# First full version of the hybrid SSD / sparse-attention gated block: streamed split-precision GEMMs, unchunked SSD decay, top-64 mask attention, gated merge and final norm

A Trainium2 kernel in Tile, reviewed for correctness before it was run.

## The reference

~~~python
import jax, jax.numpy as jnp
from jax import lax
import numpy as np
D_MODEL = 2048
BATCH = 1
SEQ = 256
DEPTH = 1
CHUNK = 64
EPS = 1e-6
SSM_D_INNER = 2048
SSM_HEAD_DIM = 64
SSM_HEADS = SSM_D_INNER // SSM_HEAD_DIM
SSM_GROUPS = 4
SSM_HEADS_PER_GROUP = SSM_HEADS // SSM_GROUPS
SSM_STATE = 128
SSM_CONV = 4
SSD_CHUNK = 64
SSM_CONV_DIM = SSM_D_INNER + 2 * SSM_GROUPS * SSM_STATE
ATTN_HEADS = 16
ATTN_HEAD_DIM = 128
ATTN_D = ATTN_HEADS * ATTN_HEAD_DIM
IDX_HEADS = 16
IDX_HEAD_DIM = 64
TOPK_MAX = 256
ATTN_SCALE = ATTN_HEAD_DIM ** -0.5
IDX_SCALE = (IDX_HEAD_DIM ** -0.5) * (IDX_HEADS ** -0.5)
N_BRANCHES = 2
IN_SPLITS = (
    SSM_D_INNER,
    SSM_CONV_DIM,
    SSM_HEADS,
    ATTN_D,
    ATTN_D,
    ATTN_D,
    ATTN_D,
    IDX_HEADS * IDX_HEAD_DIM,
    IDX_HEAD_DIM,
    IDX_HEADS,
    N_BRANCHES * D_MODEL,
)
D_IN = sum(IN_SPLITS)
BRANCH_IN = SSM_D_INNER + ATTN_D
kernel_name = "hybrid_ssd_dsa_gated_block"
def rmsnorm(x, g):
    xf = x.astype(jnp.float32)
    y = xf * lax.rsqrt(jnp.mean(xf * xf, axis=-1, keepdims=True) + EPS)
    return (y * g.astype(jnp.float32)).astype(x.dtype)
def causal_dwconv(u, w, b):
    L = u.shape[1]
    up = jnp.pad(u, ((0, 0), (SSM_CONV - 1, 0), (0, 0)))
    out = up[:, 0:L] * w[0]
    for k in range(1, SSM_CONV):
        out = out + up[:, k:k + L] * w[k]
    return out + b
def ssd_scan(xh, dt, a_neg, bm, cm):
    bsz, L = xh.shape[:2]
    nc = L // SSD_CHUNK
    def to_chunks(t):
        return jnp.moveaxis(t.reshape(bsz, nc, SSD_CHUNK, *t.shape[2:]), 1, 0)
    tri = jnp.tril(jnp.ones((SSD_CHUNK, SSD_CHUNK), dtype=bool))[None, :, :, None, None]
    def step(h, inp):
        xc, dtc, bc, cc = inp
        acum = jnp.cumsum(dtc * a_neg, axis=1)
        diff = acum[:, :, None] - acum[:, None, :]
        decay = jnp.exp(jnp.where(tri, diff, -jnp.inf))
        cb = jnp.einsum('btgn,bsgn->btsg', cc, bc)
        y_diag = jnp.einsum('btsg,btsgi,bsgi,bsgip->btgip', cb, decay, dtc, xc)
        y_off = jnp.einsum('btgn,bgipn,btgi->btgip', cc, h, jnp.exp(acum))
        a_last = acum[:, -1]
        w_s = jnp.exp(a_last[:, None] - acum) * dtc
        h_new = jnp.exp(a_last)[..., None, None] * h + jnp.einsum('bsgn,bsgi,bsgip->bgipn', bc, w_s, xc)
        return h_new, y_diag + y_off
    h0 = jnp.zeros((bsz, SSM_GROUPS, SSM_HEADS_PER_GROUP, SSM_HEAD_DIM, SSM_STATE), jnp.float32)
    _, ys = lax.scan(step, h0, (to_chunks(xh), to_chunks(dt), to_chunks(bm), to_chunks(cm)))
    return jnp.moveaxis(ys, 0, 1).reshape(bsz, L, SSM_GROUPS, SSM_HEADS_PER_GROUP, SSM_HEAD_DIM)
def ssd_branch(z, xbc_raw, dt_raw, conv_w, conv_b, dt_bias, a_log, d_skip, gn_m):
    bsz, L = z.shape[:2]
    xbc = jax.nn.silu(causal_dwconv(xbc_raw, conv_w, conv_b)).astype(jnp.float32)
    gn = SSM_GROUPS * SSM_STATE
    xs = xbc[..., :SSM_D_INNER]
    bm = xbc[..., SSM_D_INNER:SSM_D_INNER + gn].reshape(bsz, L, SSM_GROUPS, SSM_STATE)
    cm = xbc[..., SSM_D_INNER + gn:].reshape(bsz, L, SSM_GROUPS, SSM_STATE)
    xh = xs.reshape(bsz, L, SSM_GROUPS, SSM_HEADS_PER_GROUP, SSM_HEAD_DIM)
    dt = jax.nn.softplus(dt_raw.astype(jnp.float32) + dt_bias.astype(jnp.float32))
    dt = dt.reshape(bsz, L, SSM_GROUPS, SSM_HEADS_PER_GROUP)
    a_neg = -jnp.exp(a_log.astype(jnp.float32)).reshape(SSM_GROUPS, SSM_HEADS_PER_GROUP)
    y = ssd_scan(xh, dt, a_neg, bm, cm)
    y = y + d_skip.astype(jnp.float32).reshape(SSM_GROUPS, SSM_HEADS_PER_GROUP)[:, :, None] * xh
    y = y.reshape(bsz, L, SSM_D_INNER) * jax.nn.silu(z.astype(jnp.float32))
    yg = y.reshape(bsz, L, SSM_GROUPS, -1)
    yg = yg * lax.rsqrt(jnp.mean(yg * yg, axis=-1, keepdims=True) + EPS)
    y = yg.reshape(bsz, L, SSM_D_INNER) * gn_m.astype(jnp.float32)
    return y.astype(z.dtype)
def dsa_branch(q, k, v, gate, q_idx, k_idx, w_idx):
    bsz, L = q.shape[:2]
    nq = L // CHUNK
    topk = min(TOPK_MAX, L // 4)
    key_pos = jnp.arange(L)
    def to_chunks(t):
        return jnp.moveaxis(t.reshape(bsz, nq, CHUNK, *t.shape[2:]), 1, 0)
    qh = q.reshape(bsz, L, ATTN_HEADS, ATTN_HEAD_DIM)
    qi = q_idx.reshape(bsz, L, IDX_HEADS, IDX_HEAD_DIM)
    def block(inp):
        c, qb, qib, wb = inp
        s = jnp.einsum('bthd,bsd->bths', qib, k_idx, preferred_element_type=jnp.float32)
        score = jnp.einsum('bths,bth->bts', jax.nn.relu(s), wb.astype(jnp.float32)) * IDX_SCALE
        visible = key_pos < (c + 1) * CHUNK
        score = jnp.where(visible[None, None, :], score, -jnp.inf)
        top_val, top_idx = lax.top_k(score, topk)
        valid = jnp.isfinite(top_val)
        kg = jax.vmap(lambda kb, ib: kb[ib])(k, top_idx)
        vg = jax.vmap(lambda vb, ib: vb[ib])(v, top_idx)
        kg = kg.reshape(bsz, CHUNK, topk, ATTN_HEADS, ATTN_HEAD_DIM)
        vg = vg.reshape(bsz, CHUNK, topk, ATTN_HEADS, ATTN_HEAD_DIM)
        logits = jnp.einsum('bthd,btkhd->bthk', qb, kg, preferred_element_type=jnp.float32) * ATTN_SCALE
        logits = jnp.where(valid[:, :, None, :], logits, -jnp.inf)
        p = jax.nn.softmax(logits, axis=-1)
        return jnp.einsum('bthk,btkhd->bthd', p.astype(vg.dtype), vg)
    outs = lax.map(block, (jnp.arange(nq), to_chunks(qh), to_chunks(qi), to_chunks(w_idx)))
    o = jnp.moveaxis(outs, 0, 1).reshape(bsz, L, ATTN_D)
    return o * jax.nn.silu(gate)
def setup_inputs(seed: int = 0) -> dict:
    key = jax.random.key(seed)
    ks = jax.random.split(key, 14)
    f32 = jnp.float32
    x = jax.random.normal(ks[0], (BATCH, SEQ, D_MODEL), f32)
    w_in = jax.random.normal(ks[1], (DEPTH, D_MODEL, D_IN), f32) * D_MODEL ** -0.5
    conv_w = jax.random.normal(ks[2], (DEPTH, SSM_CONV, SSM_CONV_DIM), f32) * SSM_CONV ** -0.5
    conv_b = jax.random.normal(ks[3], (DEPTH, SSM_CONV_DIM), f32) * 0.02
    dt0 = jnp.exp(jax.random.uniform(ks[4], (DEPTH, SSM_HEADS), f32, np.log(1e-3), np.log(1e-1)))
    dt_bias = dt0 + jnp.log(-jnp.expm1(-dt0))
    a_log = jnp.log(jax.random.uniform(ks[5], (DEPTH, SSM_HEADS), f32, 1.0, 16.0))
    d_skip = 1.0 + 0.1 * jax.random.normal(ks[6], (DEPTH, SSM_HEADS), f32)
    gn_m = 1.0 + 0.02 * jax.random.normal(ks[7], (DEPTH, SSM_D_INNER), f32)
    gate_bias = 0.02 * jax.random.normal(ks[8], (DEPTH, N_BRANCHES * D_MODEL), f32)
    w_branch = jax.random.normal(ks[9], (DEPTH, BRANCH_IN, D_MODEL), f32) * (BRANCH_IN // N_BRANCHES) ** -0.5
    w_out = jax.random.normal(ks[10], (DEPTH, D_MODEL, D_MODEL), f32) * D_MODEL ** -0.5
    norm_in = 1.0 + 0.02 * jax.random.normal(ks[11], (DEPTH, D_MODEL), f32)
    norm_final = 1.0 + 0.02 * jax.random.normal(ks[12], (D_MODEL,), f32)
    return {"x": x, "w_in": w_in, "conv_w": conv_w, "conv_b": conv_b, "dt_bias": dt_bias,
            "a_log": a_log, "d_skip": d_skip, "gn_m": gn_m, "gate_bias": gate_bias,
            "w_branch": w_branch, "w_out": w_out, "norm_in": norm_in, "norm_final": norm_final}
def reference(x, w_in, conv_w, conv_b, dt_bias, a_log, d_skip, gn_m, gate_bias,
              w_branch, w_out, norm_in, norm_final):
    offsets = list(np.cumsum(IN_SPLITS)[:-1])
    for i in range(DEPTH):
        h = rmsnorm(x, norm_in[i])
        proj = jnp.einsum('bld,de->ble', h, w_in[i])
        (z, xbc_raw, dt_raw, q, k, v, gate_a, q_idx, k_idx, w_idx, gates) = jnp.split(proj, offsets, axis=-1)
        y_m = ssd_branch(z, xbc_raw, dt_raw, conv_w[i], conv_b[i], dt_bias[i], a_log[i], d_skip[i], gn_m[i])
        y_a = dsa_branch(q, k, v, gate_a, q_idx, k_idx, w_idx)
        o_m = jnp.einsum('ble,ed->bld', y_m, w_branch[i, :SSM_D_INNER])
        o_a = jnp.einsum('ble,ed->bld', y_a, w_branch[i, SSM_D_INNER:])
        g = jax.nn.sigmoid(gates + gate_bias[i])
        merged = g[..., :D_MODEL] * o_m + g[..., D_MODEL:] * o_a
        x = x + jnp.einsum('bld,de->ble', merged, w_out[i])
    return rmsnorm(x, norm_final)
_drawn_inputs = setup_inputs
def setup_inputs(seed=0):
    import zlib
    import numpy as np
    out = dict(_drawn_inputs(seed))
    spreads = {}
    factors = {'conv_b': 13.696,
     'gn_m': 85.09,
     'gate_bias': 8.0,
     'norm_in': 3.484,
     'norm_final': 24.634,
     'd_skip': 49.142}
    for name, (base, spread) in spreads.items():
        noise = np.random.default_rng([zlib.crc32(name.encode()), seed]).standard_normal(out[name].shape)
        drawn = base * np.exp(spread * noise) if base else spread * noise
        out[name] = __import__('jax').numpy.asarray(drawn.astype(out[name].dtype))
    for name, factor in factors.items():
        out[name] = (out[name] * factor).astype(out[name].dtype)
    return out
~~~

## The kernel

A first version; none has passed the check yet.

The kernel computes the whole block on one core. It streams 192 packed weight chunks and splits each fp32 operand into an fp32r high and low part, so three fast matmuls give close to fp32 accuracy. The chunked SSD scan is rewritten as one masked decay matrix per head over 256 tokens. Top-k gather is replaced by an additive mask built with eight rounds of max-8 and match-replace. RMSNorm is factored out as a per-token scale applied after each projection.

~~~python
import numpy as np
from contextlib import ExitStack
import concourse.bacc as bacc
import concourse.bass as bass
import concourse.tile as tile
from concourse import mybir
from concourse.bass_utils import run_bass_kernel_spmd
from concourse.masks import make_identity
from concourse._compat import with_exitstack
F32 = mybir.dt.float32
F32R = mybir.dt.float32r
AF = mybir.ActivationFunctionType
ALU = mybir.AluOpType
PSUM = bass.MemoryType.PSUM
DRAM = bass.MemoryType.DRAM
P = 128
T = 256
D = 2048
KB = 16
EPS = 1e-6
BIG = 3.0e38
TAKEN = -3.4e38
FMAX = 3.4028234663852886e38
ATT_SCALE = 128.0 ** -0.5
Z0, XS0, B0, C0, DT0 = 0, 2048, 4096, 4608, 5120
Q0, K0, V0, G0, QI0, KI0, WI0, GM0, GA0 = 5152, 7200, 9248, 11296, 13344, 14368, 14432, 14448, 16496
PN, PCW, PCB, PGN, PGB, PDT, PAL = 0, 16, 112, 136, 152, 184, 185
NPAR = 186
def unit_list():
    us = []
    for g in range(4):
        us.append(("T", "in", 0, (B0 + 128 * g, C0 + 128 * g)))
        for a in range(2):
            c = XS0 + 512 * g + 256 * a
            us.append(("T", "in", 0, (c, c + 128)))
        us.append(("N", "in", 0, Z0 + 512 * g))
    for j in range(4):
        us.append(("T", "in", 0, (QI0 + 256 * j, QI0 + 256 * j + 128)))
    for j in range(8):
        us.append(("T", "in", 0, (GM0 + 256 * j, GM0 + 256 * j + 128)))
        us.append(("T", "br", 0, (256 * j, 256 * j + 128)))
    for j in range(4):
        us.append(("N", "in", 0, V0 + 512 * j))
    for j in range(8):
        for c in (K0, Q0, G0):
            us.append(("T", "in", 0, (c + 256 * j, c + 256 * j + 128)))
    for j in range(8):
        us.append(("T", "in", 0, (GA0 + 256 * j, GA0 + 256 * j + 128)))
    for j in range(8):
        us.append(("T", "br", D, (256 * j, 256 * j + 128)))
    for j in range(4):
        us.append(("N", "out", 0, 512 * j))
    return us
UNITS = unit_list()
NCHUNK = sum(2 if u[0] == "T" else 4 for u in UNITS)
@with_exitstack
def block_kernel(ctx, tc, W, w0, xT, xn, par, dsk, nf, out):
    nc = tc.nc
    mm = nc.tensor.matmul
    const = ctx.enter_context(tc.tile_pool(name="const", bufs=1))
    acts = ctx.enter_context(tc.tile_pool(name="acts", bufs=1))
    wraw = ctx.enter_context(tc.tile_pool(name="wraw", bufs=3))
    whi = ctx.enter_context(tc.tile_pool(name="whi", bufs=3))
    wlo = ctx.enter_context(tc.tile_pool(name="wlo", bufs=3))
    dram = ctx.enter_context(tc.tile_pool(name="dram", bufs=1, space=DRAM))
    pacc = ctx.enter_context(tc.tile_pool(name="pacc", bufs=3, space=PSUM))
    paux = ctx.enter_context(tc.tile_pool(name="paux", bufs=5, space=PSUM))
    def acc_tile(name):
        return pacc.tile([P, 2, T], F32, tag="acc", name=name)
    def aux_tile(shape, name):
        return paux.tile(shape, F32, tag="aux", name=name)
    state = {"unit": 0, "chunk": 0}
    def split(raw, n, shape):
        hi = whi.tile([P, 2048], F32R, tag="hi", name="hi")
        lo = wlo.tile([P, 2048], F32R, tag="lo", name="lo")
        nc.scalar.activation(hi[:, :n], raw[:, :n], AF.Copy)
        nc.vector.tensor_sub(lo[:, :n], raw[:, :n], hi[:, :n].bitcast(F32))
        return hi, lo
    def next_chunk():
        i = state["chunk"]
        state["chunk"] += 1
        raw = wraw.tile([P, 2048], F32, tag="raw", name="raw")
        nc.sync.dma_start(raw, W[i])
        return split(raw, 2048, None)
    def gemm_t(ah, al):
        assert UNITS[state["unit"]][0] == "T"
        state["unit"] += 1
        acc = acc_tile("acc_t")
        for half in range(2):
            hi, lo = next_chunk()
            hv = hi.rearrange("p (k b c) -> p k b c", k=8, b=2)
            lv = lo.rearrange("p (k b c) -> p k b c", k=8, b=2)
            for k in range(8):
                kk = half * 8 + k
                for cb in range(2):
                    first = kk == 0 and cb == 0
                    last = kk == KB - 1
                    mm(acc[:, cb, :], hv[:, k, cb], ah[:, kk, :], start=first, stop=False,
                       skip_group_check=True)
                    mm(acc[:, cb, :], hv[:, k, cb], al[:, kk, :], start=False, stop=False,
                       skip_group_check=True)
                    mm(acc[:, cb, :], lv[:, k, cb], ah[:, kk, :], start=False, stop=last,
                       skip_group_check=True)
        return acc
    def gemm_n(ah, al):
        assert UNITS[state["unit"]][0] == "N"
        state["unit"] += 1
        acc = [pacc.tile([P, 512], F32, tag="acc", name=f"acc_n{tb}") for tb in range(2)]
        for q in range(4):
            hi, lo = next_chunk()
            hv = hi.rearrange("p (k c) -> p k c", k=4)
            lv = lo.rearrange("p (k c) -> p k c", k=4)
            for k in range(4):
                kk = q * 4 + k
                for tb in range(2):
                    ts = slice(tb * P, tb * P + P)
                    mm(acc[tb], ah[:, kk, ts], hv[:, k, :], start=kk == 0, stop=False)
                    mm(acc[tb], al[:, kk, ts], hv[:, k, :], start=False, stop=False)
                    mm(acc[tb], ah[:, kk, ts], lv[:, k, :], start=False, stop=kk == KB - 1)
        return acc
    part = const.tile([P, NPAR], F32, name="part")
    nc.scalar.dma_start(part, par)
    xh = acts.tile([P, KB, T], F32R, name="xh")
    xl = acts.tile([P, KB, T], F32R, name="xl")
    w0h = []
    ssum = const.tile([P, T], F32, name="ssum")
    ones = const.tile([P, P], F32, name="ones")
    nc.gpsimd.memset(ones, 1.0)
    mhalf = const.tile([P, T], F32, name="mhalf")
    nc.gpsimd.memset(mhalf, -0.5)
    ident = const.tile([P, P], F32, name="ident")
    make_identity(nc, ident)
    with tc.tile_pool(name="xin", bufs=1) as xin:
        xraw = xin.tile([P, KB, T], F32, name="xraw")
        sq = xin.tile([P, KB, T], F32, name="sq")
        w0r = xin.tile([P, KB, 112], F32, name="w0r")
        xTv = xT.rearrange("p (k t) -> p k t", t=T)
        w0v = w0.rearrange("p (k c) -> p k c", c=112)
        w0hi = xin.tile([P, KB, 112], F32R, name="w0hi")
        w0lo = xin.tile([P, KB, 112], F32R, name="w0lo")
        for q in range(4):
            ks = slice(4 * q, 4 * q + 4)
            nc.sync.dma_start(xraw[:, ks, :], xTv[:, ks, :])
            nc.sync.dma_start(w0r[:, ks, :], w0v[:, ks, :])
            for k in range(4 * q, 4 * q + 4):
                nc.scalar.activation(xh[:, k, :], xraw[:, k, :], AF.Copy, scale=part[:, PN + k:PN + k + 1])
                nc.vector.scalar_tensor_tensor(xl[:, k, :], xraw[:, k, :], part[:, PN + k:PN + k + 1],
                                               xh[:, k, :].bitcast(F32), ALU.mult, ALU.subtract)
            nc.vector.tensor_copy(w0hi[:, ks, :], w0r[:, ks, :])
            nc.vector.tensor_sub(w0lo[:, ks, :], w0r[:, ks, :], w0hi[:, ks, :].bitcast(F32))
            nc.scalar.activation(sq[:, ks, :], xraw[:, ks, :], AF.Square)
        acc0 = aux_tile([P, T], "acc0")
        for k in range(KB):
            mm(acc0[:112], w0hi[:, k, :], xh[:, k, :], start=k == 0, stop=False)
            mm(acc0[:112], w0hi[:, k, :], xl[:, k, :], start=False, stop=False)
            mm(acc0[:112], w0lo[:, k, :], xh[:, k, :], start=False, stop=k == KB - 1)
        for n in (8, 4, 2):
            nc.gpsimd.tensor_add(sq[:, :n, :], sq[:, :n, :], sq[:, n:2 * n, :])
        nc.gpsimd.tensor_add(ssum, sq[:, 0, :], sq[:, 1, :])
        pss = aux_tile([P, T], "pss")
        mm(pss, ones, ssum, start=True, stop=True)
        rbc = const.tile([P, T], F32, name="rbc")
        nc.vector.tensor_scalar(rbc, pss, 1.0 / D, EPS, ALU.mult, ALU.add)
        nc.gpsimd.tensor_tensor(rbc, rbc, mhalf, op=ALU.pow)
        rbc2 = rbc[:, None, :].to_broadcast([P, 2, T])
        prn = aux_tile([P, 2], "prn")
        rn = const.tile([P, 2], F32, name="rn")
        for tb in range(2):
            mm(prn[:, tb:tb + 1], rbc[:, tb * P:tb * P + P], ident[:, 0:1], start=True, stop=True)
        nc.vector.tensor_copy(rn, prn)
        kidx = const.tile([P, T], F32, name="kidx")
        kdw = const.tile([P, T], F32, name="kdw")
        nc.vector.tensor_mul(kidx[:64], acc0[:64], rbc[:64])
        nc.vector.tensor_mul(kdw[64:112], acc0[64:112], rbc[64:112])
        nc.scalar.dma_start(kidx[64:128], kidx[0:64])
    tri = const.tile([P, 384], F32, name="tri")
    nc.gpsimd.memset(tri, 1.0)
    for o in (0, 256):
        nc.gpsimd.affine_select(tri[:, o:o + P], tri[:, o:o + P], pattern=[[1, P]],
                                compare_op=ALU.is_ge, fill=0.0, base=0, channel_multiplier=-1)
    dskb = const.tile([P, 32], F32, name="dskb")
    nc.scalar.dma_start(dskb, dsk.partition_broadcast(P))
    nat = const.tile([P, 352], F32, name="nat")
    adr = dram.tile([32, T], F32, name="adr")
    H = slice(64, 96)
    with tc.tile_pool(name="dtp", bufs=1) as dtp:
        def t32(name, w=T):
            return dtp.tile([P, w], F32, name=name)
        xd, ab, e, s, s2, pl, m0 = (t32(n) for n in ("xd", "ab", "e", "s", "s2", "pl", "m0"))
        dt, al, R, rmask = (t32(n) for n in ("dt", "al", "R", "rmask"))
        an = t32("an", 1)
        Z = dtp.tile([P, 6, P], F32, name="Z")
        nc.gpsimd.memset(rmask[H], 1.0)
        nc.gpsimd.memset(rmask[H].rearrange("p (c i) -> p c i", i=64)[:, :, 0:1], 0.0)
        nc.vector.tensor_scalar(xd[H], kdw[H], part[H, PDT:PDT + 1], None, ALU.add)
        nc.vector.scalar_tensor_tensor(ab[H], xd[H], -1.0, xd[H], ALU.mult, ALU.max)
        nc.scalar.activation(e[H], ab[H], AF.Exp, scale=-1.0)
        nc.scalar.activation(an[H], part[H, PAL:PAL + 1], AF.Exp)
        nc.vector.tensor_scalar(s2[H], e[H], 2.0, None, ALU.add)
        nc.vector.reciprocal(s2[H], s2[H])
        nc.vector.tensor_mul(s[H], e[H], s2[H])
        nc.vector.tensor_mul(s2[H], s[H], s[H])
        nc.vector.tensor_scalar(pl[H], s2[H], 1.0 / 15.0, None, ALU.mult)
        for n in (13, 11, 9, 7, 5, 3):
            nc.vector.scalar_tensor_tensor(pl[H], pl[H], 1.0 / n, s2[H], ALU.add, ALU.mult)
        nc.vector.scalar_tensor_tensor(pl[H], pl[H], 1.0, s[H], ALU.add, ALU.mult)
        nc.vector.tensor_scalar(m0[H], xd[H], 0.0, None, ALU.max)
        nc.vector.scalar_tensor_tensor(dt[H], pl[H], 2.0, m0[H], ALU.mult, ALU.add)
        nc.vector.tensor_scalar(ab[H], dt[H], an[H], -1.0, ALU.mult, ALU.mult)
        nc.vector.tensor_tensor_scan(al[H], rmask[H], ab[H], 0.0, ALU.mult, ALU.add)
        nc.scalar.dma_start(adr, al[H])
        alv = al[H].rearrange("p (c i) -> p c i", i=64)
        nc.vector.tensor_sub(R[H].rearrange("p (c i) -> p c i", i=64),
                             alv[:, :, 63:64].to_broadcast([32, 4, 64]), alv)
        A1, A2 = al[H, 127:128], al[H, 191:192]
        for zi, o in ((0, 0), (4, P)):
            nc.vector.tensor_scalar(Z[H, zi, :], al[H, o:o + P], -1.0, None, ALU.mult)
        nc.vector.tensor_copy(Z[H, 1, 0:64], R[H, 0:64])
        nc.vector.tensor_copy(Z[H, 1, 64:P], Z[H, 0, 64:P])
        nc.vector.tensor_scalar(Z[H, 2, 0:64], R[H, 0:64], A1, None, ALU.add)
        nc.vector.tensor_copy(Z[H, 2, 64:P], R[H, 64:P])
        nc.vector.tensor_scalar(Z[H, 3, :], Z[H, 2, :], A2, None, ALU.add)
        nc.vector.tensor_copy(Z[H, 5, 0:64], R[H, P:P + 64])
        nc.vector.tensor_copy(Z[H, 5, 64:P], Z[H, 4, 64:P])
        pn = aux_tile([P, 352], "pn")
        for i in range(6):
            nc.tensor.transpose(pn[:, 32 * i:32 * i + 32], Z[H, i, :], ident[H, H])
        for tb in range(2):
            o = 192 + 32 * tb
            nc.tensor.transpose(pn[:, o:o + 32], dt[H, tb * P:tb * P + P], ident[H, H])
            o = 256 + 48 * tb
            nc.tensor.transpose(pn[:, o:o + 48], kdw[64:112, tb * P:tb * P + P], ident[64:112, 64:112])
        nc.vector.tensor_copy(nat[:, 0:256], pn[:, 0:256])
        nc.vector.tensor_scalar(nat[:, 256:352], pn[:, 256:352], 1.0 / 32.0, None, ALU.mult)
    S0 = nat[:, 0:128].rearrange("p (c h) -> p h c", h=32)
    S1 = nat[:, 128:192].rearrange("p (c h) -> p h c", h=32)
    dtn = nat[:, 192:256].rearrange("p (b h) -> p b h", h=32)
    def widx(tb, h):
        o = 256 + 48 * tb + 32 + h
        return nat[:, o:o + 1]
    yh = acts.tile([P, KB, T], F32R, name="yh")
    yl = acts.tile([P, KB, T], F32R, name="yl")
    with tc.tile_pool(name="grp", bufs=1) as grp, tc.tile_pool(name="grp2", bufs=2) as grp2:
        def conv_silu(acc, blocks, pool, name):
            u = grp.tile([P, 2, T], F32, tag="u", name="u")
            c = grp2.tile([P, 2, T], F32, tag="c", name="c")
            o = pool.tile([P, 2, T], F32, tag=name, name=name)
            nc.vector.tensor_mul(u, acc, rbc2)
            for b, blk in enumerate(blocks):
                wv = [part[:, PCW + 4 * blk + k:PCW + 4 * blk + k + 1] for k in range(4)]
                nc.scalar.activation(c[:, b, :], u[:, b, :], AF.Identity,
                                     bias=part[:, PCB + blk:PCB + blk + 1], scale=wv[3])
                for sh in (1, 2, 3):
                    nc.vector.scalar_tensor_tensor(c[:, b, sh:], u[:, b, :T - sh], wv[3 - sh],
                                                   c[:, b, sh:], ALU.mult, ALU.add)
            nc.scalar.activation(o, c, AF.Silu)
            return o
        for g in range(4):
            acb = grp.tile([P, 8, T], F32, tag="acb", name="acb")
            nc.scalar.dma_start(acb, adr[8 * g:8 * g + 8, :].partition_broadcast(P))
            acc = gemm_t(xh, xl)
            bc = conv_silu(acc, (16 + g, 20 + g), grp, "bc")
            pcb = aux_tile([P, 384], "pcb")
            mm(pcb[:, 0:256], bc[:, 0, 0:P], bc[:, 1, :], start=True, stop=False, skip_group_check=True)
            mm(pcb[:, 256:384], bc[:, 0, P:T], bc[:, 1, P:T], start=False, stop=True, skip_group_check=True)
            cbt = grp2.tile([P, 384], F32, tag="cbt", name="cbt")
            nc.vector.tensor_mul(cbt, pcb, tri)
            xdt = grp.tile([P, 2, 512], F32, tag="xdt", name="xdt")
            xD = grp.tile([P, 2, 512], F32, tag="xD", name="xD")
            for a in range(2):
                acc = gemm_t(xh, xl)
                xs = conv_silu(acc, (4 * g + 2 * a, 4 * g + 2 * a + 1), grp2, "xs")
                px = aux_tile([P, 2, 4, 64], "px")
                pxf = px.rearrange("p b h c -> p b (h c)")
                for tb in range(2):
                    for cb in range(2):
                        nc.tensor.transpose(pxf[:, tb, cb * P:cb * P + P], xs[:, cb, tb * P:tb * P + P], ident)
                hs = slice(8 * g + 4 * a, 8 * g + 4 * a + 4)
                ov = slice(256 * a, 256 * a + 256)
                nc.vector.tensor_mul(xdt[:, :, ov].rearrange("p b (h c) -> p b h c", c=64), px,
                                     dtn[:, :, hs][:, :, :, None].to_broadcast([P, 2, 4, 64]))
                nc.vector.tensor_mul(xD[:, :, ov].rearrange("p b (h c) -> p b h c", c=64), px,
                                     dskb[:, None, hs, None].to_broadcast([P, 2, 4, 64]))
            M = []
            for a in range(2):
                E = grp2.tile([P, 4, 384], F32, tag="E", name="E")
                hs = slice(8 * g + 4 * a, 8 * g + 4 * a + 4)
                as_ = acb[:, 4 * a:4 * a + 4, :]
                nc.vector.tensor_tensor(E[:, :, 0:256].rearrange("p h (c i) -> p h c i", i=64),
                                        as_.rearrange("p h (c i) -> p h c i", i=64),
                                        S0[:, hs, :, None].to_broadcast([P, 4, 4, 64]), op=ALU.add)
                nc.vector.tensor_tensor(E[:, :, 256:384].rearrange("p h (c i) -> p h c i", i=64),
                                        as_[:, :, P:T].rearrange("p h (c i) -> p h c i", i=64),
                                        S1[:, hs, :, None].to_broadcast([P, 4, 2, 64]), op=ALU.add)
                nc.vector.tensor_scalar(E, E, 0.0, None, ALU.min)
                nc.scalar.activation(E, E, AF.Exp)
                nc.vector.tensor_mul(E, E, cbt[:, None, :].to_broadcast([P, 4, 384]))
                M.append(E)
            accz = gemm_n(xh, xl)
            sz = grp.tile([P, 2, 512], F32, tag="sz", name="sz")
            for tb in range(2):
                nc.scalar.activation(sz[:, tb, :], accz[tb], AF.Silu, scale=rn[:, tb:tb + 1])
            ss = grp2.tile([P, 2], F32, tag="ss", name="ss")
            yt = grp.tile([P, 2, 512], F32, tag="yt", name="yt")
            for tb in range(2):
                py = aux_tile([P, 512], "py")
                for h in range(8):
                    E = M[h // 4][:, h % 4, :]
                    hc = slice(64 * h, 64 * h + 64)
                    if tb == 0:
                        mm(py[:, hc], E[:, 0:P], xdt[:, 0, hc], start=h == 0, stop=h == 7,
                           skip_group_check=True)
                    else:
                        mm(py[:, hc], E[:, P:T], xdt[:, 0, hc], start=h == 0, stop=False,
                           skip_group_check=True)
                        mm(py[:, hc], E[:, T:384], xdt[:, 1, hc], start=False, stop=h == 7,
                           skip_group_check=True)
                nc.vector.tensor_add(yt[:, tb, :], py, xD[:, tb, :])
                nc.vector.tensor_mul(yt[:, tb, :], yt[:, tb, :], sz[:, tb, :])
                nc.scalar.activation(sz[:, tb, :], yt[:, tb, :], AF.Square, accum_out=ss[:, tb:tb + 1])
            nc.gpsimd.tensor_scalar(ss, ss, 1.0 / 512.0, EPS, ALU.mult, ALU.add)
            nc.gpsimd.tensor_tensor(ss, ss, mhalf[:, 0:2], op=ALU.pow)
            for tb in range(2):
                nc.vector.tensor_scalar(yt[:, tb, :], yt[:, tb, :], ss[:, tb:tb + 1], None, ALU.mult)
            for a in range(2):
                pt = aux_tile([P, 2, T], "pt")
                for cb in range(2):
                    for tb in range(2):
                        nc.tensor.transpose(pt[:, cb, tb * P:tb * P + P],
                                            yt[:, tb, 256 * a + cb * P:256 * a + cb * P + P], ident)
                for cb in range(2):
                    k = 4 * g + 2 * a + cb
                    gn = part[:, PGN + k:PGN + k + 1]
                    nc.scalar.activation(yh[:, k, :], pt[:, cb, :], AF.Copy, scale=gn)
                    nc.vector.scalar_tensor_tensor(yl[:, k, :], pt[:, cb, :], gn, yh[:, k, :].bitcast(F32),
                                                   ALU.mult, ALU.subtract)
    late = ctx.enter_context(tc.tile_pool(name="late", bufs=1))
    big = ctx.enter_context(tc.tile_pool(name="big", bufs=1))
    mb = late.tile([P, 384], F32, name="mb")
    merged = late.tile([P, KB, T], F32, name="merged")
    phase = ExitStack()
    tmp = phase.enter_context(tc.tile_pool(name="idx", bufs=2))
    sc = tmp.tile([P, 384], F32, name="sc", bufs=1)
    for j in range(4):
        acc = gemm_t(xh, xl)
        qi = tmp.tile([P, 2, T], F32, tag="qi", name="qi")
        nc.vector.tensor_mul(qi, acc, rbc2)
        for cb in range(2):
            for hb in range(2):
                h = 4 * j + 2 * cb + hb
                r = slice(64 * hb, 64 * hb + 64)
                pi = aux_tile([P, 384], "pi")
                mm(pi[:, 0:P], qi[r, cb, 0:P], kidx[r, 0:P], start=True, stop=False, skip_group_check=True)
                mm(pi[:, P:384], qi[r, cb, P:T], kidx[r, :], start=False, stop=True, skip_group_check=True)
                rl = tmp.tile([P, 384], F32, tag="rl", name="rl")
                nc.scalar.activation(rl, pi, AF.Relu)
                for tb, c in ((0, slice(0, P)), (1, slice(P, 384))):
                    if h == 0:
                        nc.vector.tensor_scalar(sc[:, c], rl[:, c], widx(tb, h), None, ALU.mult)
                    else:
                        nc.vector.scalar_tensor_tensor(sc[:, c], rl[:, c], widx(tb, h), sc[:, c],
                                                       ALU.mult, ALU.add)
    hidden = (slice(64, P), slice(P + 192, 384))
    for c in hidden:
        nc.vector.memset(sc[0:64, c], -BIG)
    wk = tmp.tile([P, 384], F32, name="wk", bufs=1)
    m8 = tmp.tile([P, 16], F32, name="m8", bufs=1)
    nc.vector.tensor_copy(wk, sc)
    for r in range(8):
        for i, c in enumerate((slice(0, P), slice(P, 384))):
            b8 = m8[:, 8 * i:8 * i + 8]
            nc.vector.max(b8, wk[:, c])
            nc.vector.match_replace(wk[:, c], in_to_replace=b8, in_values=wk[:, c], imm_value=TAKEN)
    nc.vector.tensor_scalar(mb, wk, TAKEN, None, ALU.is_equal)
    nc.vector.scalar_tensor_tensor(mb, sc, FMAX, mb, ALU.is_le, ALU.mult)
    nc.vector.scalar_tensor_tensor(mb, sc, -FMAX, mb, ALU.is_ge, ALU.mult)
    nc.vector.tensor_scalar(mb, mb, -1.0, BIG, ALU.add, ALU.mult)
    for c in hidden:
        nc.vector.memset(mb[0:64, c], -BIG)
    phase.close()
    tmp = phase.enter_context(tc.tile_pool(name="att", bufs=2))
    def gate_bias(i):
        return part[:, PGB + i:PGB + i + 1]
    for j in range(8):
        acc = gemm_t(xh, xl)
        sg = tmp.tile([P, 2, T], F32, tag="sg", name="sgm")
        nc.vector.tensor_mul(sg, acc, rbc2)
        for cb in range(2):
            nc.scalar.activation(sg[:, cb, :], sg[:, cb, :], AF.Sigmoid, bias=gate_bias(2 * j + cb))
        acc = gemm_t(yh, yl)
        nc.vector.tensor_mul(merged[:, 2 * j:2 * j + 2, :], acc, sg)
    v = big.tile([P, 2, D], F32, tag="big", name="v")
    for j in range(4):
        acc = gemm_n(xh, xl)
        for tb in range(2):
            nc.scalar.activation(v[:, tb, 512 * j:512 * j + 512], acc[tb], AF.Copy, scale=rn[:, tb:tb + 1])
    for j in range(8):
        kq = []
        for name in ("kT", "qT"):
            acc = gemm_t(xh, xl)
            t = tmp.tile([P, 2, T], F32, tag=name, name=name)
            nc.vector.tensor_mul(t, acc, rbc2)
            kq.append(t)
        kT, qT = kq
        pT = []
        for hh in range(2):
            pl = aux_tile([P, 384], "pl")
            mm(pl[:, 0:P], qT[:, hh, 0:P], kT[:, hh, 0:P], start=True, stop=False, skip_group_check=True)
            mm(pl[:, P:384], qT[:, hh, P:T], kT[:, hh, :], start=False, stop=True, skip_group_check=True)
            le = tmp.tile([P, 384], F32, tag="le", name="le")
            st = tmp.tile([P, 4], F32, tag="st", name="st")
            cs = (slice(0, P), slice(P, 384))
            for tb, c in enumerate(cs):
                nc.vector.tensor_tensor_reduce(out=le[:, c], in0=pl[:, c], in1=mb[:, c], scale=-ATT_SCALE,
                                               scalar=FMAX, op0=ALU.add, op1=ALU.min,
                                               accum_out=st[:, tb:tb + 1])
            for tb, c in enumerate(cs):
                nc.scalar.activation(le[:, c], le[:, c], AF.Exp, scale=-1.0, bias=st[:, tb:tb + 1],
                                     accum_out=st[:, 2 + tb:3 + tb])
            nc.vector.reciprocal(st[:, 2:4], st[:, 2:4])
            for tb, c in enumerate(cs):
                nc.vector.tensor_scalar(le[:, c], le[:, c], st[:, 2 + tb:3 + tb], None, ALU.mult)
            pp = aux_tile([P, 384], "pp")
            for i in range(3):
                nc.tensor.transpose(pp[:, i * P:i * P + P], le[:, i * P:i * P + P], ident)
            t = tmp.tile([P, 384], F32, tag="pT", name="pT")
            nc.scalar.activation(t, pp, AF.Copy)
            pT.append(t)
        acc = gemm_t(xh, xl)
        sg = tmp.tile([P, 2, T], F32, tag="sg", name="sga")
        nc.vector.tensor_mul(sg, acc, rbc2)
        nc.scalar.activation(sg, sg, AF.Silu)
        po = aux_tile([P, 2, T], "po")
        for hh in range(2):
            c = slice(256 * j + P * hh, 256 * j + P * hh + P)
            mm(po[:, hh, :], v[:, 0, c], pT[hh][:, 0:T], start=hh == 0, stop=False, skip_group_check=True)
            mm(po[:, hh, P:T], v[:, 1, c], pT[hh][:, T:384], start=False, stop=True, skip_group_check=True)
        nc.vector.tensor_mul(sg, po, sg)
        nc.scalar.activation(yh[:, 2 * j:2 * j + 2, :], sg, AF.Copy)
        nc.vector.tensor_sub(yl[:, 2 * j:2 * j + 2, :], sg, yh[:, 2 * j:2 * j + 2, :].bitcast(F32))
    ga = big.tile([P, KB, T], F32, tag="big", name="ga")
    for j in range(8):
        acc = gemm_t(xh, xl)
        gs = ga[:, 2 * j:2 * j + 2, :]
        nc.vector.tensor_mul(gs, acc, rbc2)
        for cb in range(2):
            nc.scalar.activation(ga[:, 2 * j + cb, :], ga[:, 2 * j + cb, :], AF.Sigmoid,
                                 bias=gate_bias(16 + 2 * j + cb))
    phase.close()
    tmp = ctx.enter_context(tc.tile_pool(name="fin", bufs=2))
    mh, ml = xh, xl
    for j in range(8):
        js = slice(2 * j, 2 * j + 2)
        acc = gemm_t(yh, yl)
        t = tmp.tile([P, 2, T], F32, tag="sg", name="mt")
        nc.vector.tensor_mul(t, acc, ga[:, js, :])
        nc.vector.tensor_add(t, t, merged[:, js, :])
        nc.scalar.activation(mh[:, js, :], t, AF.Copy)
        nc.vector.tensor_sub(ml[:, js, :], t, mh[:, js, :].bitcast(F32))
    x1 = big.tile([P, 2, D], F32, tag="big", name="x1")
    nfb = late.tile([P, D], F32, name="nfb")
    nc.scalar.dma_start(nfb, nf.partition_broadcast(P))
    sf = late.tile([P, 2, 4], F32, name="sf")
    xnv = xn.rearrange("p (b d) -> p b d", b=2)
    for j in range(4):
        js = slice(512 * j, 512 * j + 512)
        xr = tmp.tile([P, 2, 512], F32, tag="xr", name="xr")
        nc.scalar.dma_start(xr, xnv[:, :, js])
        acc = gemm_n(mh, ml)
        for tb in range(2):
            nc.vector.tensor_add(x1[:, tb, js], acc[tb], xr[:, tb, :])
            nc.scalar.activation(xr[:, tb, :], x1[:, tb, js], AF.Square, accum_out=sf[:, tb, j:j + 1])
            nc.vector.tensor_mul(x1[:, tb, js], x1[:, tb, js], nfb[:, js])
    rf = late.tile([P, 2], F32, name="rf")
    nc.vector.tensor_reduce(rf, sf, axis=mybir.AxisListType.X, op=ALU.add)
    nc.gpsimd.tensor_scalar(rf, rf, 1.0 / D, EPS, ALU.mult, ALU.add)
    nc.gpsimd.tensor_tensor(rf, rf, mhalf[:, 0:2], op=ALU.pow)
    outv = out.rearrange("(b p) d -> p b d", p=P)
    for tb in range(2):
        for j in range(2):
            js = slice(1024 * j, 1024 * j + 1024)
            if j == 0:
                nc.vector.tensor_scalar(x1[:, tb, js], x1[:, tb, js], rf[:, tb:tb + 1], None, ALU.mult)
            else:
                nc.scalar.activation(x1[:, tb, js], x1[:, tb, js], AF.Copy, scale=rf[:, tb:tb + 1])
            nc.sync.dma_start(outv[:, tb, js], x1[:, tb, js])
    assert state["unit"] == len(UNITS) and state["chunk"] == NCHUNK
def pack_weights(w_in, w_branch, w_out):
    src = {"in": w_in, "br": w_branch, "out": w_out}
    W = np.empty((NCHUNK, P, 2048), np.float32)
    i = 0
    for kind, s, r0, c in UNITS:
        w = src[s]
        if kind == "T":
            v = W[i:i + 2].reshape(2, P, 8, 2, P)
            for b in range(2):
                v[:, :, :, b, :] = w[r0:r0 + D, c[b]:c[b] + P].reshape(2, 8, P, P).transpose(0, 2, 1, 3)
            i += 2
        else:
            v = W[i:i + 4].reshape(4, P, 4, 512)
            v[...] = w[r0:r0 + D, c:c + 512].reshape(4, 4, P, 512).transpose(0, 2, 1, 3)
            i += 4
    return W
def kernel(x, w_in, conv_w, conv_b, dt_bias, a_log, d_skip, gn_m, gate_bias,
           w_branch, w_out, norm_in, norm_final):
    f = lambda a: np.asarray(a)
    x2, win = f(x)[0], f(w_in)[0]
    def cols(a, n):
        return np.ascontiguousarray(a.reshape(n, P).T)
    par = np.zeros((P, NPAR), np.float32)
    par[:, PN:PN + 16] = cols(f(norm_in)[0], 16)
    par[:, PCW:PCW + 96] = f(conv_w)[0].reshape(4, 24, P).transpose(2, 1, 0).reshape(P, 96)
    par[:, PCB:PCB + 24] = cols(f(conv_b)[0], 24)
    par[:, PGN:PGN + 16] = cols(f(gn_m)[0], 16)
    par[:, PGB:PGB + 32] = cols(f(gate_bias)[0], 32)
    par[64:96, PDT] = f(dt_bias)[0]
    par[64:96, PAL] = f(a_log)[0]
    w0 = np.concatenate([win[:, KI0:KI0 + 64], win[:, DT0:DT0 + 32], win[:, WI0:WI0 + 16]], axis=1)
    arrays = {
        "W": pack_weights(win, f(w_branch)[0], f(w_out)[0]),
        "w0": np.ascontiguousarray(w0.reshape(KB, P, 112).transpose(1, 0, 2)).reshape(P, KB * 112),
        "xT": np.ascontiguousarray(x2.T.reshape(KB, P, T).transpose(1, 0, 2)).reshape(P, KB * T),
        "xn": np.ascontiguousarray(x2.reshape(2, P, D).transpose(1, 0, 2)).reshape(P, 2 * D),
        "par": par,
        "dsk": np.ascontiguousarray(f(d_skip)[0]),
        "nf": np.ascontiguousarray(f(norm_final)),
    }
    nc = bacc.Bacc("TRN2", target_bir_lowering=False, num_devices=1)
    args = [nc.dram_tensor(n, a.shape, F32, kind="ExternalInput").ap() for n, a in arrays.items()]
    args.append(nc.dram_tensor("out", (T, D), F32, kind="ExternalOutput").ap())
    with tile.TileContext(nc) as tc:
        block_kernel(tc, *args)
    r = run_bass_kernel_spmd(nc, [arrays], core_ids=[0])
    return r.results[0]["out"].reshape(1, T, D)
~~~

## The check

The check is the build for the chip, then a run in the instruction-level simulator with its race detector on. The run must end, and the outputs must be finite and agree with the reference within bounds. The ways it can end:

A. it passes
B. a data race: two accesses to the same memory (SBUF, PSUM or DRAM) that nothing orders, a PSUM bank conflict among them
C. a semaphore race: a wait that different increments can meet, or an increment or clear that is not ordered with a wait and can change what the wait sees
D. deadlock or hang: instructions wait on each other for ever, whether the build finds the cycle, the simulator stops, or the run times out
E. NaN or inf turns up in an output or on the way
F. wrong values: finite, but they differ from the reference by more than the check allows
G. a read of memory that was never written or still holds another tile's data, or an access out of bounds
H. the build refuses the kernel: no space, an operand or instruction that the hardware rules do not allow, or a check of the builder such as low-precision accumulation
I. the chip stops the program with an error

## The review, before the run

**SBUF space.** Per partition: `const` is about 10,016 B, `acts` 65,536 and the three weight pools 73,728, so the base is 149,280.
- `xin` adds 54,272, giving 203,552.
- `grp` plus `grp2` add 52,288, giving 201,568.
- `late` 26,176, `big` 16,384 and `att` 18,496 give 210,336.

The Trainium skill's "SBUF — State Buffer" leaves about 208 KiB (212,992 B) usable. The attention phase fits with about 2.6 KB to spare. This is tight but legal.

**PSUM.** `pacc` takes 3 banks and `paux` 5, so all 8 are used. The largest tile is 2,048 B, exactly one bank. `gemm_n` holds two `acc` slots and evacuates both before the next GEMM. At most two aux tiles (`acc0` with `pss`, then `acc0` with `prn`) must coexist.

**Shared-bank accumulation.** `first = kk == 0 and cb == 0` starts once per bank. The `cb=1` half then finds its bits clear and overwrites, then adds. The same idiom in `pcb`, `pi`, `pl`, `py` and `po` uses disjoint columns, or columns meant to accumulate. This matches the zero-region rule in the skill's "PSUM — Partial Sum Buffer". Transposes sharing a bank are complete writes, and a later start clears bits, not data.

**Slots and order.** `E` has two buffers and `M` holds exactly two. `pT` also has two live and two buffers. `v`, `ga` and `x1` share tag `big`, and each is last read before the next is first written. Program order is therefore a valid schedule for every tag. The `adr` round trip goes through a tracked DRAM tile. `mh, ml = xh, xl` overwrites activations only after the `GA0` projections have read them.

**Weights.** There are 72 T units × 2 plus 12 N units × 4, which is 192 chunks. The `UNITS` order matches the call order in every phase. `pack_weights` and the `rearrange` views agree, and the column offsets sum correctly to 14448 and 16496 for the gates.

**SSD.** `rmask` resets the scan every 64 tokens. `Z` 0–3 serve keys 0–127 and `Z` 4–5 serve keys 128–255. For chunk distance two or three, `A1` and `A2` are added as required. Same-chunk future pairs are clamped by `ALU.min` and zeroed by `tri`. All six `Z` planes are fully written. Softplus uses the atanh series with s ≤ 1/3, so truncation is near 1e-9.

**Top-k.** Eight rounds of eight give 64. Rows of chunk 0 have exactly 64 visible keys, so hidden entries at -3e38 are never taken. `TAKEN` lies below them and is finite in fp32. The `is_equal` test needs the immediate rounded to fp32 exactly as match-replace rounds it. The 1/32 index scale is folded into `nat`. Rounding could swap a borderline key: gaps near the median are about 0.02 of the score spread against errors near 1e-6, so this is unlikely.

**Softmax.** Masked entries become (logit − 3e38)·(−0.088) ≈ +2.65e37, finite, and exp of the negative is 0. The row minimum, seeded with `FMAX`, is minus the true maximum. This depends on `tensor_tensor_reduce` scaling after op0. If scaling came first, masked entries would win the minimum.

**Operand rules.** No Vector instruction has two PSUM inputs. Dual SBUF inputs start in the same quadrant. GpSimd never touches PSUM. Pow runs as a GpSimd tensor-tensor operation. Matmul operands based at partition 64 have matching bases, including the 48-row transpose. Broadcast patterns need at most three free dimensions.

**Uninitialised reads.** `kdw` is read only on 64:112, `dtp` tiles only on 64:96, and `sc`, `st`, `sf` and `x1` are fully written before being read.

**PSUM conflicts.** ScalarE and VectorE both read `pt`, but they belong to one tile, and Tile serializes same-bank accesses within it.

The place deserving least trust is `nc.vector.tensor_tensor_reduce(out=le[:, c], ... scale=-ATT_SCALE, scalar=FMAX, op0=ALU.add, op1=ALU.min`, for its operation order and legality. The SBUF margin in that same phase comes next. The traced dataflow shows no definite fault.

Chances: A 54%, B 5%, C 2%, D 6%, E 3%, F 13%, G 4%, H 12%, I 1%.

Forecast: A

## The result

The version passed the check.

## Why

Only one run is shown, and it passed. The broken variants below are reasoned from the code and were not run.

**Shared-bank accumulation.** `gemm_t` interleaves two column blocks in one 2 KiB bank, with `first = kk == 0 and cb == 0`. That single start clears the bank's written bits. The first `cb=1` matmul then overwrites its own columns, and later ones add. With `kk == 0` alone, the `cb=1` start would come after three `cb=0` matmuls and clear their bits. At `kk=1`, `cb=0` would overwrite and lose the first 128 of 2048 contraction rows: finite but wrong. `start=hh == 0` for `po` and `start=h == 0` for `py` follow the same rule.

**Masked decay.** `acb` broadcasts the in-chunk cumulative sum, and each `Z` plane supplies the key side for one query chunk. For keys in chunk 0, distance two adds `A1` and distance three adds `A2` as well; for keys in chunk 1, distance two adds `A2`. Future pairs can have positive exponents, so `nc.vector.tensor_scalar(E, E, 0.0, None, ALU.min)` stands before the `Exp`. `tri`, folded into `cbt`, then zeroes those pairs. Without the clamp, a large exponent could give inf, and inf times zero is NaN.

**Top-64 mask.** Eight rounds of eight match `min(256, 256 // 4)`. The order `TAKEN` (-3.4e38) below `-BIG` (-3.0e38) keeps chosen entries from being picked again before hidden ones, and all constants are finite. If the `is_equal` immediate differed from the replaced value, every key would be masked and attention would become a uniform average. The passing values are strong evidence that the two agree.

**Masked softmax.** With `scale=-ATT_SCALE` and `op1=ALU.min`, the reduction gives minus the row maximum. This is right only if scaling follows `op0`. Scaling first would leave masked entries near -3e38, and they would win the minimum. The pass strongly favours scaling after the add, although no separate test isolates it.

**Reused tiles.** `yh` and `yl` hold the SSD output, which `gemm_t(yh, yl)` reads in the `merged` loop. The attention loop then overwrites them. `mh, ml = xh, xl` is filled only after the last `xh` projection, the gate loop for `ga`. `v`, `ga` and `x1` share one `big` slot, and in code order each is last read before the next is first written. Tile therefore has a schedule without a cycle and adds the waits. `mb` lives in `late`, so it survives `phase.close()`.

**Index scores.** Heads at partitions 64–127 use `kidx[64:128]`, filled by `nc.scalar.dma_start(kidx[64:128], kidx[0:64])`, so both operands start at the same partition. These matmuls take plain fp32, and the projections that feed them use the three-product split. Both protect the selection boundary.

**Weight stream.** 72 × 2 + 12 × 4 = 192 chunks. The call order matches `UNITS`, but the asserts check only kind and totals. Exchanging `K0` and `Q0` in the list would pass every assert and give wrong attention.

**Space.** The attention phase comes to 210,336 B per partition against about 212,992 B. The build accepted it.

**Not settled.** The check's bounds and the actual error are not shown. Nor is it shown how close any top-64 boundary came to swapping, or whether the three-product split was needed.

## On a chip

The Trainium skill's "ScalarE: Activation LUTs" measures exp on trn2 off by up to 165 ULP over [1,2) and says each function's table is fitted to its own error budget. Nothing shown compares the simulator's float32r rounding or the exact result of `match_replace` and `is_equal` on `TAKEN` with a chip. The selection of 64 keys is the place where small differences could matter most.

## The review in hindsight

The forecast was right. What decided it was tracing whole dataflows: the six `Z` planes against chunk distance, the single start per bank, and the unit list against the calls.

It also chose its doubt well. It named `tensor_tensor_reduce` as least trusted and said what the wrong operation order would do: "masked entries would win the minimum". No line of the kernel closes that point, so keeping F at 13% was fair.

There are three gaps. It wrote that future pairs "are clamped by `ALU.min` and zeroed by `tri`" without saying why both are needed: `tri` alone could meet inf times zero. It also mentioned only same-chunk pairs there, although `tri` equally covers keys in a later chunk. The figure "about 0.02 of the score spread" for top-k gaps was given without derivation, and the pass does not confirm it.

## What to carry to other kernels

When several accumulation groups are open at once in a PSUM bank, list the matmuls in issue order and check that only the first into that bank × quadrant starts and that the groups use disjoint columns, because on trn2 a start clears the written bits of the whole bank there. When a mask is applied by multiplication after an exponential, check that masked exponents are bounded before the exponential. When weights are streamed from a packed list, compare the list with the calls entry by entry, since asserts on kind and count do not see exchanged columns.
